# A change to a kernel

A Trainium2 kernel in Tile for eight cores. Each change is traced through the code before it is run; then its result is given, and at the end why.

## The inputs

From the reference program:

~~~python
D_MODEL = 1024
BATCH = 1
SEQ = 512
DEPTH = 2
HEAD_DIM = 64
BLK = 128
GRID_W = 64
WIN_HEADS = 4
WIN_KV_HEADS = 2
WINDOW = 128
MLA_HEADS = 4
MLA_Q_RANK = 256
MLA_KV_RANK = 128
MLA_NOPE = 64
MLA_ROPE = 32
MLA_V = 64
AX_HEADS = 4
AX_KV_HEADS = 2
DIFF_HEADS = 4
DIFF_QK = 32
DIFF_V = 64
A_COLS = (WIN_HEADS + 2 * WIN_KV_HEADS) * HEAD_DIM
B_COLS = MLA_Q_RANK + MLA_KV_RANK + MLA_ROPE
C_COLS = (AX_HEADS + 2 * AX_KV_HEADS) * HEAD_DIM
D_COLS = DIFF_HEADS * (4 * DIFF_QK + DIFF_V)
N_IN = A_COLS + B_COLS + C_COLS + D_COLS
D_MIX = WIN_HEADS * HEAD_DIM + MLA_HEADS * MLA_V + AX_HEADS * HEAD_DIM + DIFF_HEADS * DIFF_V
D_FF = 2816
ROPE_BASE = 10000.0
NORM_EPS = 1e-5
NEG_INF = -1e30
kernel_name = "hybrid_parallel_heads_deepnorm_encoder"
_drawn_inputs = setup_float32
def setup_float32(seed: int = 0) -> dict:
    key = jax.random.key(0)
    ks = jax.random.split(key, 20)
    f32 = jnp.float32
    beta = (8 * DEPTH) ** -0.25
    def nrm(k, shape, scale):
        return jax.random.normal(k, shape, f32) * scale
    return {
        "x": nrm(ks[0], (BATCH, SEQ, D_MODEL), 1.0),
        "w_in": nrm(ks[1], (DEPTH, D_MODEL, N_IN), D_MODEL ** -0.5),
        "win_sink": nrm(ks[2], (DEPTH, WIN_HEADS), 0.5),
        "mla_q_norm": 1.0 + nrm(ks[3], (DEPTH, MLA_Q_RANK), 0.02),
        "mla_w_uq": nrm(ks[4], (DEPTH, MLA_Q_RANK, MLA_HEADS * (MLA_NOPE + MLA_ROPE)), MLA_Q_RANK ** -0.5),
        "mla_kv_norm": 1.0 + nrm(ks[5], (DEPTH, MLA_KV_RANK), 0.02),
        "mla_w_ukv": nrm(ks[6], (DEPTH, MLA_KV_RANK, MLA_HEADS * (MLA_NOPE + MLA_V)), MLA_KV_RANK ** -0.5),
        "ax_q_norm": 1.0 + nrm(ks[7], (DEPTH, HEAD_DIM), 0.02),
        "ax_k_norm": 1.0 + nrm(ks[8], (DEPTH, HEAD_DIM), 0.02),
        "diff_lambda": nrm(ks[9], (DEPTH, 4, DIFF_QK), 0.1),
        "diff_subln": 1.0 + nrm(ks[10], (DEPTH, DIFF_V), 0.02),
        "w_out": nrm(ks[11], (DEPTH, D_MIX, D_MODEL), beta * D_MIX ** -0.5),
        "ffn_w_gu": nrm(ks[12], (DEPTH, 2, D_MODEL, 2 * D_FF), D_MODEL ** -0.5),
        "ffn_w_down": nrm(ks[13], (DEPTH, 2, D_FF, D_MODEL), beta * D_FF ** -0.5),
        "ln_g": 1.0 + nrm(ks[14], (DEPTH, 3, D_MODEL), 0.02),
        "ln_b": nrm(ks[15], (DEPTH, 3, D_MODEL), 0.02),
    }
def setup_float32(seed=0):
    import zlib
    import numpy as np
    out = dict(_drawn_inputs(seed))
    spreads = {}
    factors = {'win_sink': 8.0,
     'mla_q_norm': 8.0,
     'mla_kv_norm': 8.0,
     'ax_q_norm': 8.0,
     'ax_k_norm': 8.0,
     'diff_lambda': 4.214,
     'diff_subln': 8.0}
    for name, (base, spread) in spreads.items():
        noise = np.random.default_rng([zlib.crc32(name.encode()), seed]).standard_normal(out[name].shape)
        drawn = base * np.exp(spread * noise) if base else spread * noise
        out[name] = __import__('jax').numpy.asarray(drawn.astype(out[name].dtype))
    for name, factor in factors.items():
        out[name] = (out[name] * factor).astype(out[name].dtype)
    return out
def setup_inputs():
    return {k: jnp.asarray(v).astype(jnp.bfloat16) for k, v in setup_float32(0).items()}
~~~

## The kernel

This version passes the check below. Parts that the changes do not touch are left out, as marked.

~~~python
import math
import ml_dtypes
import numpy as np
import concourse.bass as bass
from concourse import mybir
F32 = mybir.dt.float32
F16 = mybir.dt.float16
BF16 = mybir.dt.bfloat16
ACT = mybir.ActivationFunctionType
OP = mybir.AluOpType
AX = mybir.AxisListType
NCORE = 8
GROUPS = [list(range(NCORE))]
S = 512
D = 1024
DFF = 2816
FF = DFF // NCORE
OWN = S // NCORE
NCH = 2
CT = OWN // NCH
CN = CT * NCORE
KT = D // 128
# ... lines 23 to 34 left out
def _host_tables():
# ... lines 36 to 49 left out
    for r in range(NCORE):
        sl = slice(r * OWN, (r + 1) * OWN)
# ... lines 52 to 73 left out
    cb = np.zeros((128, 9, 128), np.float32)
# ... lines 75 to 84 left out
    cb[0, 8] = 1.0
# ... lines 86 to 92 left out
class Kern:
# ... lines 94 to 96 left out
        self.const = es(tc.sbuf_pool(name="const", bufs=1))
# ... lines 98 to 102 left out
    def pbig(self):
        return self.big.tile([128, 512], F32, name="pb", tag="pb")
# ... lines 105 to 112 left out
    def exchange(self, dst, src, **kw):
        with self.tc.collective(replica_groups=GROUPS, shared_outs=[dst], sems=1) as cc:
            inc = cc.remote_dma_broadcast_einops(dst, src, remote_sem=cc.sems[0], **kw)
            cc.wait_inc(cc.sems[0], inc, acquire=[dst])
    def constants_a(self):
        nc = self.nc
        self.tabs = _host_tables()
        self.idb = self.const.tile([128, 128], BF16, name="idb")
# ... lines 121 to 123 left out
    def constants_b(self):
        nc, ins = self.nc, self.ins
        dist_a, dist_d, rope, sel, c16, cb = self.tabs
# ... lines 127 to 130 left out
        self.cb = self.const.tile([128, 9, 128], BF16, name="cb")
        self.c16 = self.const.tile([128, 7, 128], F16, name="c16")
        self.tab_a = self.const.tile([64, 512], BF16, name="tab_a")
        self.tab_d = self.const.tile([64, 512], F16, name="tab_d")
        self.rope = self.const.tile([128, 4, OWN], F32, name="rope")
        self.sel = self.const.tile([128, 4, 2, 96], F16, name="sel")
        self.vec = vec = self.const.tile([128, 128], BF16, name="vec")
        self.row = row = self.const.tile([1, 264], BF16, name="row")
# ... lines 139 to 149 left out
        load(self.cb[:].rearrange("p a b -> p (a b)"), nc.inline_tensor(cb, name="tab_cb")[:, :])
# ... lines 151 to 153 left out
        load(self.tab_d[:], nc.inline_tensor(dist_d, name="tab_dd")[bass.ds(pid * OWN, OWN), :])
        load(self.sel[:].rearrange("p a b c -> p (a b c)"), nc.inline_tensor(sel, name="tab_sel")[:, :])
        self.ident = self.c16[:, 0, :]
        self.ident_half = self.c16[:, 1, :]
        self.stack = self.c16[:, 2, 0:64]
        self.epsb = self.const.tile([128, 1], F32, name="epsb")
        nc.vector.memset(self.epsb[:], EPS)
# ... lines 161 to 168 stand in the diff
        nc.vector.tensor_copy(vb[:], pv[:])
        vt = self.const.tile([128, 128], F32, name="vt")
        nc.vector.tensor_copy(vt[:], vb[:])
        self.vt = vt
        pr = self.psmall()
        nc.tensor.matmul(pr[:, 0:4], self.cb[:, 5, :], vb[:, 102:106], start=True, stop=True)
        vr = self.const.tile([128, 4], F32, name="vr")
        nc.vector.tensor_copy(vr[:], pr[:, 0:4])
        self.axt = []
        for l in range(2):
            a = self.const.tile([128, 4, OWN], F32, name=f"axt{l}")
            for j in range(2):
# ... lines 181 to 183 left out
                nc.vector.tensor_scalar(a[:, 2 * j, :], self.rope[:, 2, :], gc, sc, OP.mult, OP.mult)
                nc.vector.tensor_scalar(a[:, 2 * j + 1, :], self.rope[:, 3, :], gr, sc, OP.mult, OP.mult)
            self.axt.append(a)
        pb = self.psmall()
        nc.tensor.matmul(pb[:, 0:264], self.cb[0:1, 8, :], row[:], start=True, stop=True)
        bc = self.const.tile([128, 264], F32, name="bc")
        nc.vector.tensor_copy(bc[:], pb[:, 0:264])
        sink = self.const.tile([128, 2], F32, name="sink")
# ... lines 192 to 194 left out
        nsink = self.const.tile([128, 2], F32, name="nsink")
        nc.vector.tensor_scalar(nsink[:], sink[:], -1.0, None, OP.mult)
        self.sink, self.nsink = sink, nsink
        lp = bc[:, 8:264].rearrange("p (l a b d) -> p l a b d", l=2, a=2, b=2)
        pr_ = self.const.tile([128, 2, 2, 32], F32, name="lamprod")
        nc.vector.tensor_tensor(pr_[:], lp[:, :, :, 0, :], lp[:, :, :, 1, :], OP.mult)
        ls = self.const.tile([128, 2, 2], F32, name="lamsum")
        nc.vector.tensor_reduce(out=ls[:], in_=pr_[:], axis=AX.X, op=OP.add)
        le = self.const.tile([128, 2, 2], F32, name="lamexp")
        nc.scalar.activation(le[:], ls[:], ACT.Exp)
        lamv = self.const.tile([128, 2], F32, name="lamv")
        sub = self.const.tile([128, 2], F32, name="sublng")
# ... lines 207 to 214 left out
    def evac_on(self, which, out, in_):
        if which:
            self.nc.scalar.copy(out, in_)
        else:
            self.nc.vector.tensor_copy(out, in_)
# ... lines 220 to 275 left out
    def prep_small(self, l, w):
# ... lines 277 to 289 left out
        uv = self.wp.tile([128, 256], BF16, name=f"uv{l}", tag="uv")
# ... lines 291 to 300 left out
    def warm(self, n):
        ps = self.psmall()
        for _ in range(n):
            self.nc.tensor.matmul(ps[:], self.zero[:, 0:128], self.zero[:], start=True, stop=True)
    def prep_rot(self, l, w):
        nc = self.nc
        rot = self.rot
        sv = w["in"][:, :, 896:1312].rearrange("p k (a h e) -> p k a h e", h=2, e=16)
        dv = rot[:, :, 32:448].rearrange("p k (a h e) -> p k a h e", h=2, e=16)
        for k in range(KT):
            for h in range(2):
                nc.vector.tensor_copy(dv[:, k, :, h, :], sv[:, k, :, 1 - h, :])
        nc.vector.tensor_copy(rot[:, :, 0:32], w["in"][:, :, 896:928])
        w["rot"] = rot
# ... lines 315 to 318 left out
    def start_x2(self):
        nc = self.nc
        self.X = self.new_x()
# ... lines 322 to 324 left out
        xs = []
# ... lines 326 to 331 left out
    def new_xs(self, c):
        return self.act.tile([128, KT, CT], F16, name="xs", tag=f"xs{c}", bufs=1)
    def gather_x(self, c, xs):
        xg = self.act.tile([128, NCORE, KT * CT], F16, name="xg", tag=f"xg{c}", bufs=1)
        self.exchange(xg[:], xs[:].rearrange("p k t -> p (k t)"), repeat="R p f -> S p R f")
        return xg
    def new_x(self):
        return [self.act.tile([128, KT, CT], F32, name="X", tag=f"X{c}") for c in range(NCH)]
    def gu(self, xg, W, h, m):
        nc = self.nc
        m0, mn = FFM[m]
        xv = xg[:].rearrange("p r (k t) -> p r k t", k=KT)
# ... lines 344 to 350 left out
        sl = self.act.tile([128, CN], F32, name="sl", tag="sl")
# ... lines 352 to 355 left out
    def down(self, W, h, ys, mps):
        nc = self.nc
        for mp in mps:
            pd = self.pbig()
            for mm in range(2):
                m = 2 * mp + mm
                for kk, (k0, kn) in enumerate(FFM):
                    nc.tensor.matmul(pd[:, mm * CN:(mm + 1) * CN], W[1][0:kn, kk, m * 128:(m + 1) * 128], h[0:kn, kk, :],
                                     start=(kk == 0), stop=(kk == 2))
            self.evac_on(mp % 2, ys[:, :, 2 * mp:2 * mp + 2, :].rearrange("p s m t -> p m s t"),
                         pd[:].rearrange("p (m s t) -> p m s t", m=2, s=NCORE))
    def scatter(self, ys):
        rv = self.act.tile([128, NCORE, KT * CT], F16, name="rv", tag="rv")
        self.exchange(rv[:], ys[:].rearrange("p s m t -> p s (m t)"), rearrange="R p S f -> S p R f")
        return rv
    def red(self, rv, c):
        p = self.psmall()
        for r in range(NCORE):
            self.nc.tensor.matmul(p[:, 0:KT * CT], self.ident_half, rv[:, r, :], start=(r == 0), stop=(r == NCORE - 1))
        return self.ln_begin(p[:, 0:KT * CT].rearrange("p (k t) -> p k t", k=KT), c)
    def ln_begin(self, y, c):
        nc, T = self.nc, CT
        z = self.act.tile([128, KT, T], F32, name="z", tag="z")
        nc.vector.scalar_tensor_tensor(z[:], self.X[c][:], ALPHA, y, OP.mult, OP.add)
        sb = self.act.tile([128, 2, KT, T], BF16, name="sb", tag="sb")
        nc.scalar.activation(sb[:, 1], z[:], ACT.Square)
        nc.vector.tensor_copy(sb[:, 0], z[:])
        return z, sb
    def ln_stats(self, st):
        nc, T = self.nc, CT
        z, sb = st
        ps = self.psmall()
        for k in range(KT):
            nc.tensor.matmul(ps[:, 0:2 * T], self.cb[:, 1, :], sb[:, :, k, :], start=(k == 0), stop=(k == KT - 1))
        return z, ps
    def ln_fin(self, st, c, l, i, Xn, out16, xl=None):
        nc, T = self.nc, CT
        z, ps = st
        sv = self.act.tile([128, 3, T], F32, name="st", tag="st")
        bt = lambda a: a.unsqueeze(1).to_broadcast([128, KT, T])
        li = (l * 3 + i) * KT
        bg = lambda o: self.vt[:, o + li:o + li + KT].unsqueeze(2).to_broadcast([128, KT, T])
        nc.scalar.activation(sv[:, 0, :], ps[:, 0:T], ACT.Square)
        zc = self.act.tile([128, KT, T], F32, name="zc", tag="zc")
        nc.vector.tensor_tensor(zc[:], z[:], bt(ps[:, 0:T]), OP.subtract)
        nc.vector.tensor_tensor(sv[:, 1, :], ps[:, T:2 * T], sv[:, 0, :], OP.subtract)
        self.rsqrt(sv[:, 2, :], sv[:, 1, :])
        nc.vector.tensor_tensor(zc[:], zc[:], bg(0), OP.mult)
        nc.vector.tensor_tensor(zc[:], zc[:], bt(sv[:, 2, :]), OP.mult)
        nc.vector.tensor_tensor(out16, zc[:], bg(48), OP.add)
        if Xn is not None:
            nc.vector.tensor_tensor(Xn[c][:], zc[:], bg(48), OP.add)
        if xl is not None:
            nc.vector.tensor_tensor(xl, Xn[c][:], out16, OP.subtract)
# ... lines 410 to 416 stand in the diff
        ys = [self.act.tile([128, NCORE, KT, CT], F16, name="ys", tag="ys") for _ in range(2)]
# ... lines 418 to 423 stand in the diff
        self.pump(next(pm), self.gu(xg[1], W, h[1], 0))
        self.down(W, h[0], ys[0], range(4))
        rv0 = self.scatter(ys[0])
        if mid is not None:
            mid()
        self.pump(next(pm), self.gu(xg[1], W, h[1], 1))
# ... lines 430 to 451 stand in the diff
        pQ = [None, None]
        B = {}
        def proj(p, slot, c, c0, w_, lo, o=None):
            n = KT * (2 if lo else 1)
            i = 0
            o = slot * T + c * CT if o is None else o
            for part in ((xh, xl) if lo else (xh,)):
                for k in range(KT):
                    nc.tensor.matmul(p[:, o:o + CT], w_[:, k, c0:c0 + 128], part[c][:, k, :],
                                     start=(i == 0), stop=(i == n - 1))
                    i += 1
# ... lines 463 to 470 stand in the diff
            for slot, c0 in enumerate((0, 128, 1440, 1568)):
                proj(pQ[c], slot, c, c0, win, False, slot * CT)
        def proj_q2(c):
            for slot, c0, ww, lo in ((4, 512, win, True), (5, 640, win, True), (6, 928, win, False), (7, 1056, win, False),
                                     (8, 64, rot, False), (9, 192, rot, False)):
                proj(pQ[c], slot, c, c0, ww, lo, slot * CT)
# ... lines 477 to 479 left out
        sq_ = lambda c, a, b: pQ[c][:, a * CT:b * CT]
        def scaled(n, out, in_, sc):
            nc.scalar.mul(out, in_, sc)
        def q_ad(c):
            n = 0
            for g in range(2):
                ps_ = slice(64 * g, 64 * g + 64)
                for i in range(2):
                    scaled(n, QA[c][ps_, g, i, :], pQ[c][64 * i:64 * i + 64, g * CT:(g + 1) * CT], 0.125)
                    n += 1
            for hh in range(2):
                for m in range(2):
                    ps_ = slice(64 * hh + 32 * m, 64 * hh + 32 * m + 32)
# ... lines 493 to 500 stand in the diff
            B["sqq", c], B["cqs", c] = sqq, cqs
        def q_sq2(c):
            cqs = B["cqs", c]
            for k in range(2):
                g_ = self.vt[:, 96 + 2 * l + k:97 + 2 * l + k]
                nc.vector.scalar_tensor_tensor(cqs[:, 1, k, :], sq_(c, 4 + k, 5 + k), g_, cqs[:, 0, k, :], OP.mult, OP.subtract)
        def q_stats(c):
            sqq = B["sqq", c]
            ps = self.psmall()
            for k in range(2):
                nc.tensor.matmul(ps[:, 0:CT], self.cf[:, 0, :], sqq[:, k, :], start=(k == 0), stop=(k == 1))
            nc.tensor.matmul(ps[:, CT:3 * CT], self.cf[:, 2, :], sqq[:, 2:4, :], start=True, stop=True)
            rq = m1.tile([128, 3, CT], F32, name="rq", tag=f"rq{c}")
            self.rsqrt(rq[:].rearrange("p a t -> p (a t)"), ps[:, 0:3 * CT])
            B["rq", c] = rq
        def q_axial(c):
            c1 = m1.tile([128, 2, CT], F32, name="c1", tag=f"c1{c}")
            c2 = m1.tile([128, 2, CT], F32, name="c2", tag=f"c2{c}")
            b2 = lambda a: a[:, C[c]].unsqueeze(1).to_broadcast([128, 2, CT])
            v2 = lambda a: a.rearrange("p (i t) -> p i t", i=2)
            nc.vector.tensor_tensor(c1[:], v2(sq_(c, 6, 8)), b2(axt[:, 0, :]), OP.mult)
            nc.vector.tensor_tensor(c2[:], v2(sq_(c, 8, 10)), b2(axt[:, 1, :]), OP.mult)
            nc.vector.tensor_tensor(c1[:], c1[:], c2[:], OP.add)
            B["c1", c] = c1
        def q_axial2(c):
            c1, rq = B["c1", c], B["rq", c]
            for g in range(2):
                ps_ = slice(64 * g, 64 * g + 64)
                for i in range(2):
                    pi = slice(64 * i, 64 * i + 64)
                    nc.vector.tensor_tensor(QC[c][ps_, g, i, :], c1[pi, g, :], rq[pi, 1 + g, :], OP.mult)
        def q_up(c):
            cqs = B["cqs", c]
            pU = self.psmall()
            for slot in range(4):
                n = 0
                for part in range(2):
                    for k in range(2):
                        nc.tensor.matmul(pU[:, slot * CT:(slot + 1) * CT], w["uqr"][:, k, slot, :], cqs[:, part, k, :],
                                         start=(n == 0), stop=(n == 3))
                        n += 1
            B["pU", c] = pU
        def q_up2(c):
            rq, pU = B["rq", c], B["pU", c]
            scB = 96.0 ** -0.5
            qn = m1.tile([128, 2, CT], F32, name="qn", tag=f"qn{c}")
            nc.vector.scalar_tensor_tensor(qn[:], pU[:, 0:2 * CT].rearrange("p (a t) -> p a t", a=2), scB,
                                           rq[:, 0:1, :].to_broadcast([128, 2, CT]), OP.mult, OP.mult)
            qr = m1.tile([128, 3, CT], F32, name="qr", tag=f"qr{c}")
            nc.vector.tensor_tensor(qr[:, 0, :], pU[:, 2 * CT:3 * CT], self.rope[:, 0, C[c]], OP.mult)
            nc.vector.tensor_tensor(qr[:, 1, :], pU[:, 3 * CT:4 * CT], self.rope[:, 1, C[c]], OP.mult)
            nc.vector.tensor_tensor(qr[:, 0, :], qr[:, 0, :], qr[:, 1, :], OP.add)
            nc.vector.scalar_tensor_tensor(qr[:, 2, :], qr[:, 0, :], scB, rq[:, 0, :], OP.mult, OP.mult)
            B["qn", c], B["qr", c] = qn, qr
        def q_split(c):
            qn, qr = B["qn", c], B["qr", c]
            for i in range(2):
                ps_ = slice(64 * i, 64 * i + 64)
                nc.scalar.copy(QN[c][ps_, 0, :, i, :], qn[ps_])
            qrs = m1.tile([128, 2, CT], F16, name="qrs", tag=f"qrs{c}")
            nc.scalar.copy(qrs[:, 0, :], qr[:, 2, :])
            B["qrs", c] = qrs
        def q_split2(c):
            qn, qr, qrs = B["qn", c], B["qr", c], B["qrs", c]
            for i in range(2):
                ps_ = slice(64 * i, 64 * i + 64)
                nc.vector.tensor_tensor(QN[c][ps_, 1, :, i, :], qn[ps_], QN[c][ps_, 0, :, i, :], OP.subtract)
            nc.vector.tensor_tensor(qrs[:, 1, :], qr[:, 2, :], qrs[:, 0, :], OP.subtract)
        def q_absorb(c):
            pA = self.psmall()
            for hp in range(2):
                for part in range(2):
                    nc.tensor.matmul(pA[:, hp * 64:(hp + 1) * 64], w["ukt"][:, hp, :],
                                     QN[c][:, part, hp, :, :], start=(part == 0), stop=(part == 1))
            qrs = B["qrs", c]
            for h in range(4):
# ... lines 577 to 625 stand in the diff
        rk = m1.tile([128, 2, T], F32, name="rk")
        self.rsqrt(rk[:].rearrange("p a t -> p (a t)"), ps[:, 0:2 * T])
        ck = m1.tile([128, T], F32, name="ck")
        kr = m1.tile([32, 3, T], F32, name="kr")
        nc.vector.tensor_tensor(kr[:, 0, :], pB[0:32, T:2 * T], self.rope[0:32, 0, :], OP.mult)
        nc.vector.tensor_tensor(kr[:, 1, :], pB[32:64, T:2 * T], self.rope[32:64, 1, :], OP.mult)
        nc.vector.tensor_tensor(kr[:, 2, :], kr[:, 0, :], kr[:, 1, :], OP.add)
        cc = m1.tile([128, 2, T], F32, name="ckc")
        nc.vector.tensor_tensor(cc[:, 0, :], sl(pB, 3), axt[:, 2, :], OP.mult)
        nc.vector.tensor_tensor(cc[:, 1, :], sl(pB, 4), axt[:, 3, :], OP.mult)
        nc.vector.tensor_tensor(cc[:, 0, :], cc[:, 0, :], cc[:, 1, :], OP.add)
        nc.vector.scalar_tensor_tensor(ck[:], sl(pB, 0), self.vt[:, 100 + l:101 + l], rk[:, 0, :], OP.mult, OP.mult)
        nc.scalar.copy(KS2[:, 1, :], ck[:])
        nc.scalar.copy(KS2[0:32, 3, :], kr[:, 2, :])
        nc.scalar.copy(KS2[32:64, 3, :], kr[:, 2, :])
        nc.vector.tensor_tensor(KS2[:, 0, :], cc[:, 0, :], rk[:, 1, :], OP.mult)
        nc.vector.tensor_tensor(KS2[:, 2, :], ck[:], KS2[:, 1, :], OP.subtract)
        krl = m1.tile([32, T], F16, name="krl")
        nc.vector.tensor_tensor(krl[:], kr[:, 2, :], KS2[0:32, 3, :], OP.subtract)
        nc.vector.tensor_copy(KS2[64:96, 3, :], krl[:])
        KA2 = m1.tile([128, NCORE, 4 * T], F16, name="KA2")
# ... lines 647 to 676 stand in the diff
                nc.tensor.matmul(s[:], lt, rh, start=(n == 0), stop=(n == len(mms) - 1))
            return s
        def softmax(s, sink=False):
            nm = self.act.tile([128, 4], F32, name="nm", tag="nm", bufs=4)
            nc.vector.tensor_reduce(out=nm[:, 0:1], in_=s[:], axis=AX.X, op=OP.max, negate=True)
            if sink:
                nc.vector.tensor_tensor(nm[:, 0:1], nm[:, 0:1], self.nsink[:, l:l + 1], OP.min)
            p = self.act.tile([128, 512], F16, name="p", tag="p", bufs=4)
            ex = nc.scalar.activation(p[:], s[:], ACT.Exp, bias=nm[:, 0:1], accum_out=nm[:, 1:2])
            self.pump(next(pm), ex)
# ... lines 687 to 689 left out
        def diag(rl):
            dg = self.act.tile([128, 128], F16, name="dg", tag="dg", bufs=3)
            nc.vector.tensor_scalar(dg[:], self.ident, rl, None, OP.mult)
            return dg
        def S(kind, c, t=0):
            fl = lambda a: a.rearrange("p a b q -> p (a b q)")
            if kind == "A":
                s = scores([(fl(QA[c][:]), kv1[:, 0]), (self.cb[0:64, 6 + c, :], self.tab_a[:])])
            elif kind == "D":
                s = scores([(fl(QD[c][:, t]), kv1[:, 1 + t]), (self.c16[0:64, 3 + 2 * c + t, :], self.tab_d[:])])
            elif kind == "C":
                s = scores([(fl(QC[c][:]), kv2[:, 0])])
            else:
                QB, QBr = B["QB", c], B["QBr", c]
                s = scores([(QB[:, 0], kv2[:, 1]), (QB[:, 0], kv2[:, 2]), (QB[:, 1], kv2[:, 1]),
                            (QBr[:], kv2[0:96, 3])])
            B[kind, c, t] = s
        def M(kind, c, t=0):
            B[kind, c, t] = softmax(B[kind, c, t], kind == "A")
        def G(kind, c, t=0):
            p, nm = B[kind, c, t]
            if kind == "A":
                nc.vector.tensor_tensor(nm[:, 1:2], nm[:, 1:2], nm[:, 3:4], OP.add)
            nc.vector.reciprocal(nm[:, 2:3], nm[:, 1:2])
            rl = nm[:, 2:3]
            if kind == "D":
                dg = self.act.tile([128, 64], F16, name="dgd", tag="dgd", bufs=3)
                nc.vector.tensor_scalar(dg[:], self.stack, rl, self.lamv[:, l:l + 1], OP.mult, OP.mult)
            else:
                dg = diag(rl)
            B[kind, c, t] = (p, dg)
        def P(kind, c, e):
# ... lines 722 to 728 left out
            else:
                p, dg = B[kind, c, 0]
                for j in range(4):
                    nc.tensor.matmul(pt[:, j * 128:(j + 1) * 128], p[:, j * 128:(j + 1) * 128], dg[:], start=True, stop=True)
            PT = self.act.tile([128, 512], F16, name="PT", tag="PT", bufs=3)
            self.evac_on(e, PT[:], pt[:])
            B[kind, c, "PT"] = PT
        def O(kind, c):
            PT = B[kind, c, "PT"]
            o = self.psmall()
            if kind in "AC":
                vc, k0 = (0, 0) if kind == "A" else (128, 4)
                for j in range(4):
                    nc.tensor.matmul(o[:, 0:128], VA[:, j, vc:vc + 128], PT[:, j * 128:(j + 1) * 128], start=(j == 0), stop=(j == 3))
                for g in range(2):
                    ps_ = slice(64 * g, 64 * g + 64)
                    self.evac_on(0, OT[c][ps_, k0:k0 + 2, :], o[ps_, g * 64:g * 64 + 64].rearrange("p (i t) -> p i t", i=2))
                return
            for t in range(2):
                for j in range(4):
                    if kind == "D":
                        lt, rh = VA[:, j, 256 + 128 * t:384 + 128 * t], PT[:, t * 256 + j * 64:t * 256 + j * 64 + 64]
                    else:
                        lt, rh = B["VB"][:, j, t * 128:t * 128 + 128], PT[:, j * 128 + t * 64:j * 128 + t * 64 + 64]
                    nc.tensor.matmul(o[:, t * 64:t * 64 + 64], lt, rh, start=(j == 0), stop=(j == 3))
            ov = o[:, 0:128].rearrange("p (t i q) -> p t i q", t=2, i=2)
            for i in range(2):
                ps_ = slice(64 * i, 64 * i + 64)
                dst = OD[c][ps_, :, :] if kind == "D" else OT[c][ps_, 2:4, :]
                self.evac_on(0, dst, ov[ps_, :, i, :])
            if kind == "D":
                B["od", c] = True
                sqd = m1.tile([128, 2, CT], BF16, name="sqd", tag=f"sqd{c}")
                nc.scalar.activation(sqd[:], OD[c][:], ACT.Square)
                B["sqd", c] = sqd
        def subln(c):
            ps = self.psmall()
            nc.tensor.matmul(ps[:, 0:2 * CT], self.cb[:, 4, :], B["sqd", c][:], start=True, stop=True)
            rd = m1.tile([128, 2, CT], F32, name="rd", tag=f"rd{c}")
            self.rsqrt(rd[:].rearrange("p a t -> p (a t)"), ps[:, 0:2 * CT])
            B["rd", c] = rd
# ... lines 770 to 785 stand in the diff
                for k in range(8):
# ... lines 787 to 826 stand in the diff
                f()
            for f in qact.get(n, ()):
                f()
        st1 = self.ln_stats(wout(1))
        self.ln_fin(st1, 1, l, 1, Xn, xs[1][:])
        xg1 = self.gather_x(1, xs[1])
        self.X = Xn
        return [xg0, xg1]
    def store(self, c, xb):
        nc = self.nc
        on = self.act.tile([CT, D], BF16, name="on", tag=f"on{c}", bufs=1)
        pt = self.big.tile([CT, D], BF16, name="pto", tag="pb")
        for k in range(KT):
            nc.tensor.transpose(pt[:, k * 128:(k + 1) * 128], xb[:, k, :], self.ident_b)
        for e in range(2):
            self.evac_on(e, on[:, e * 512:(e + 1) * 512], pt[:, e * 512:(e + 1) * 512])
        og = self.wp.tile([CT, NCORE, D], BF16, name="og", tag=("wo", "gu0")[c])
        self.exchange(og[:], on[:], repeat="R p f -> S p R f")
        o = self.out[0].rearrange("(r c p) n -> c p r n", r=NCORE, c=NCH)
        nc.sync.dma_start(out=o[c], in_=og[:])
    def run(self, es):
        nc = self.nc
        self.queue = []
        self.zero = self.const.tile([128, 512], BF16, name="zero")
        nc.vector.memset(self.zero[:], 0.0)
        self.W = {}
# ... lines 853 to 855 left out
        self.W[0, 0] = self.load_ffn(0, 0)
        self.pump(4)
        xs = self.start_x2()
        self.constants_b()
        self.pump(9)
        self.m1 = es(self.tc.sbuf_pool(name="mix", bufs=1))
        self.rot = self.wp.tile([128, KT, 512], BF16, name="rot")
        mk = lambda n, shape: [self.const.tile([128] + shape, F16, name=f"{n}{c}") for c in range(2)]
# ... lines 864 to 867 left out
        self.KS2 = self.const.tile([128, 4, OWN], F16, name="KS2")
        nc.vector.memset(self.KS2[96:128, 3, :], 0.0)
        for t in self.QN + self.QA + self.QC + self.QD:
            nc.vector.memset(t[:], 0.0)
        nc.vector.memset(self.rot[:, :, 448:512], 0.0)
        ET = mybir.EngineType
        with self.tc.manual_schedule(engines={ET.PE, ET.Activation, ET.DVE}):
            self.warm(10)
            self.body(xs)
# ... lines 877 to 905 stand in the diff
    from contextlib import ExitStack
    with ExitStack() as stack:
        k = Kern(tc, ins, outs, stack.enter_context)
        k.run(stack.enter_context)
~~~

## The check

Each version is built for the chip and then run in the instruction-level simulator with its race detector on. The run must end, and the outputs must be finite and agree with the reference within bounds. A version can fail by a data race, a semaphore race, a deadlock, NaN or inf, wrong values, a read of memory that it has not written, or a refusal by the build. The simulator fills memory that was never written with NaN and refuses most reads of bytes that still belong to an earlier tile. Tile gives a tile its slot at its first write; tiles of one tag take their slots in the order in which the code first writes them, while other ready work may be reordered; a deadlock over slots is found when the kernel is built. The race detector takes semaphore waits and drains, with what follows from them, as order. Queue order serves between TensorE's matmuls and transposes, except in the row-tile case below; on another engine it does not order a compute instruction's write after an earlier compute instruction's read, whatever the distance. It also counts as data races, when nothing orders them, two engines on one PSUM bank and 32-partition quadrant, reads included; two matmuls from different row tiles of one tiling mode into one bank and quadrant; and two Pool instructions in which different Q7 cores both read or both write the same 16 partitions, the cores being counted from each operand's start partition. A wait on an engine's compute instruction covers its earlier compute instructions. Most reads of SBUF or PSUM bytes last written under another tensor's name are refused, padding included.

## Change 1, to the kernel above

~~~diff
--- before.py
+++ after.py
@@ -161,8 +161,8 @@
     def constants_c(self):
         nc, ins = self.nc, self.ins
         vec, row = self.vec, self.row
-        self.cf = self.const.tile([128, 3, 128], F32, name="cf")
-        nc.vector.tensor_copy(self.cf[:], self.cb[:, 2:5, :])
+        self.cf = self.const.tile([128, 3, 128], F16, name="cf")
+        nc.vector.tensor_scalar(self.cf[:], self.cb[:, 2:5, :], 256.0, None, OP.mult)
         pv = self.small.tile([128, 128], BF16, name="pv", tag="ps")
         nc.tensor.transpose(pv[:], vec[:], self.ident_b)
         vb = self.const.tile([128, 128], BF16, name="vb")
@@ -410,7 +410,7 @@
     def rsqrt(self, y, v):
         self.nc.scalar.activation(y, v, ACT.Ln, bias=self.epsb[:, 0:1])
         self.nc.scalar.activation(y, y, ACT.Exp, scale=-0.5)
-    def ffn_phase(self, l, i, xg, pumps, mid=None):
+    def ffn_phase(self, l, i, xg, pumps, first, mid=None, between=None):
         nc = self.nc
         W = self.W[l, i]
         h = [self.act.tile([128, 3, CN], F16, name="h", tag="h") for _ in range(2)]
@@ -418,6 +418,8 @@
         pm = iter(pumps)
         for m in range(3):
             mk = self.gu(xg[0], W, h[0], m)
+            if between is not None:
+                between(m)
             self.pump(next(pm), self.gu_first if (l, i) == (0, 0) else mk)
         if (l, i) == (0, 0):
             self.constants_c()
@@ -430,22 +432,25 @@
         self.pump(next(pm), self.gu(xg[1], W, h[1], 2))
         self.ln_tables()
         st = self.red(rv0, 0)
-        self.down(W, h[1], ys[1], range(2))
-        st = self.ln_stats(st)
-        self.down(W, h[1], ys[1], range(2, 4))
-        rv1 = self.scatter(ys[1])
-        return st, rv1
+        self.down(W, h[1], ys[1], range(1))
+        first(self.ln_stats(st))
+        self.down(W, h[1], ys[1], range(1, 4))
+        return self.scatter(ys[1])
     def mid(self, l, w):
         self.prep_small(l, w)
+        if l:
+            self.prep_rot(l, w)
+    def new_xh(self):
+        m1 = self.m1
+        return ([m1.tile([128, KT, CT], F16, name="xh", tag=f"xh{c}") for c in range(2)],
+                [m1.tile([128, KT, CT], F16, name="xl", tag=f"xl{c}") for c in range(2)])
     def ln_tables(self):
         self.nc.scalar.preload_act_table_set("natural_log_exp_and_others")
-    def mixers(self, l, w, st, rv1, Xn):
+    def mixers(self, l, w, rv1, Xn, xh, xl):
         nc = self.nc
         T = OWN
         m1 = self.m1
         win = w["in"]
-        xh = [m1.tile([128, KT, CT], F16, name="xh", tag=f"xh{c}") for c in range(2)]
-        xl = [m1.tile([128, KT, CT], F16, name="xl", tag=f"xl{c}") for c in range(2)]
         xv = m1.tile([128, KT, T], F16, name="xv")
         C = [slice(0, CT), slice(CT, 2 * CT)]
         pK, pB = self.pbig(), self.pbig()
@@ -463,8 +468,9 @@
         def proj_k1(c):
             for slot, c0 in enumerate((256, 1696, 1824)):
                 proj(pK, slot, c, c0, win, False)
-        def proj_k2(c):
-            for slot, c0, ww, lo in ((0, 768, win, True), (3, 1184, win, False), (4, 320, rot, False), (1, 0, rot, True)):
+        def proj_k2(c, which=range(4)):
+            ks = ((0, 768, win, True), (3, 1184, win, False), (4, 320, rot, False), (1, 0, rot, True))
+            for slot, c0, ww, lo in (ks[i] for i in which):
                 proj(pB, slot, c, c0, ww, lo)
         def proj_q1(c):
             pQ[c] = self.pbig()
@@ -493,8 +499,8 @@
                     scaled(n, QD[c][ps_, :, hh, m, :], pQ[c][ps_, 2 * CT:4 * CT].rearrange("p (t q) -> p t q", t=2), scD)
                     n += 1
         def q_sq(c):
-            sqq = m1.tile([128, 4, CT], F32, name="sqq", tag=f"sqq{c}")
-            nc.scalar.activation(sqq[:].rearrange("p a t -> p (a t)"), sq_(c, 4, 8), ACT.Square)
+            sqq = m1.tile([128, 4, CT], F16, name="sqq", tag=f"sqq{c}")
+            nc.scalar.activation(sqq[:].rearrange("p a t -> p (a t)"), sq_(c, 4, 8), ACT.Square, scale=1.0 / 16)
             cqs = m1.tile([128, 2, 2, CT], F16, name="cqs", tag=f"cqs{c}")
             for k in range(2):
                 nc.scalar.mul(cqs[:, 0, k, :], sq_(c, 4 + k, 5 + k), self.vt[:, 96 + 2 * l + k:97 + 2 * l + k])
@@ -577,49 +583,48 @@
                 for part in range(2):
                     nc.tensor.matmul(pA[0:96, 128 + h * CT:128 + (h + 1) * CT], self.sel[:, h, part, :], qrs[:, part, :],
                                      start=(part == 0), stop=(part == 1))
+            B["pA", c] = pA
+        def q_absorb1(c):
+            pA = B["pA", c]
             QB = m1.tile([128, 2, 128], F16, name="QB", tag=f"QB{c}")
             nc.scalar.copy(QB[:, 0, :], pA[:, 0:128])
             QBr = m1.tile([96, 128], F16, name="QBr", tag=f"QBr{c}")
             nc.scalar.copy(QBr[:], pA[0:96, 128:256])
-            B["QB", c], B["QBr", c], B["pA", c] = QB, QBr, pA
+            B["QB", c], B["QBr", c] = QB, QBr
         def q_absorb2(c):
             QB = B["QB", c]
             nc.vector.tensor_tensor(QB[:, 1, :], B["pA", c][:, 0:128], QB[:, 0, :], OP.subtract)
-        self.ln_fin(st, 0, l, 0, Xn, xh[0][:], xl[0][:])
-        self.prep_rot(l, w)
+        if l == 0:
+            self.prep_rot(l, w)
         rot = w["rot"]
         proj_k1(0)
+        st = self.red(rv1, 1)
         proj_q1(0)
-        st = self.red(rv1, 1)
-        proj_k2(0)
+        proj_k2(0, (0, 1))
         st = self.ln_stats(st)
+        proj_k2(0, (2, 3))
         proj_q2(0)
         self.ln_fin(st, 1, l, 0, Xn, xh[1][:], xl[1][:])
         self.X = Xn
         q_sq(0)
         for c in range(2):
             nc.gpsimd.tensor_copy(xv[:, :, C[c]], xh[c][:])
+        q_sq2(0)
+        q_stats(0)
         proj_k1(1)
         sl = lambda p, a, b=None: p[:, a * T:(b or a + 1) * T]
         KS1 = m1.tile([128, 3, T], F16, name="KS1")
         KS2 = self.KS2
         VS = m1.tile([64, 512], F16, name="VS")
-        sqk = m1.tile([128, 2, T], F32, name="sqk")
+        sqk = m1.tile([128, 2, T], F16, name="sqk")
         nc.scalar.copy(KS1[:].rearrange("p a t -> p (a t)"), sl(pK, 0, 3))
         KA1 = m1.tile([128, NCORE, 3 * T], F16, name="KA1")
         self.exchange(KA1[:], KS1[:].rearrange("p a t -> p (a t)"), repeat="R p f -> S p R f")
-        q_sq2(0)
-        q_stats(0)
-        q_ad(0)
         proj_k2(1)
+        nc.scalar.activation(sqk[:, 0, :], sl(pB, 0), ACT.Square, scale=1.0 / 16)
+        nc.scalar.activation(sqk[:, 1, :], sl(pB, 3), ACT.Square, scale=1.0 / 16)
+        q_up(0)
         self.prep_ukt(w)
-        nc.scalar.activation(sqk[:, 0, :], sl(pB, 0), ACT.Square)
-        nc.scalar.activation(sqk[:, 1, :], sl(pB, 3), ACT.Square)
-        q_up(0)
-        q_axial(0)
-        q_up2(0)
-        q_split(0)
-        proj_q1(1)
         ps = self.psmall()
         nc.tensor.matmul(ps[:, 0:T], self.cf[:, 1, :], sqk[:, 0, :], start=True, stop=True)
         nc.tensor.matmul(ps[:, T:2 * T], self.cf[:, 2, :], sqk[:, 1, :], start=True, stop=True)
@@ -647,30 +652,14 @@
         self.exchange(KA2[:], KS2[:].rearrange("p a t -> p (a t)"), repeat="R p f -> S p R f")
         kv1 = KA1[:].rearrange("p r (a j e) -> p a j r e", a=3, j=4)
         kv2 = KA2[:].rearrange("p r (a j e) -> p a j r e", a=4, j=4)
-        proj_q2(1)
-        q_ad(1)
-        q_sq(1)
-        q_axial2(0)
-        q_split2(0)
-        q_sq2(1)
-        q_axial(1)
-        pV = self.pbig()
-        for c0, n, o in ((384, 128, 0), (1952, 256, 256), (1312, 128, 128)):
-            for k in range(KT):
-                nc.tensor.matmul(pV[0:64, o:o + n], xv[:, k, :], win[:, k, c0:c0 + n], start=(k == 0), stop=(k == KT - 1))
-        q_stats(1)
-        q_absorb(0)
-        q_up(1)
-        nc.vector.tensor_copy(VS[:], pV[0:64, :])
-        VA = m1.tile([128, 4, 512], F16, name="VA")
-        self.exchange(VA[:], VS[:], repeat="R (j p) c -> S (R p) j c", sizes={"j": 4, "p": 16})
         wo = self.load_out(l)
         self.W[l, 1] = self.load_ffn(l, 1)
         if l == 0:
             self.W[1, 0] = self.load_ffn(1, 0)
+        VA = m1.tile([128, 4, 512], F16, name="VA")
         OT = [m1.tile([128, 8, CT], F16, name="OT", tag=f"OT{c}") for c in range(2)]
         OD = [m1.tile([128, 2, CT], F32, name="OD", tag=f"OD{c}") for c in range(2)]
-        pm = iter((2, 2, 2, 1, 1, 1, 1, 1, 1, 1))
+        pm = iter((2, 2, 2, 2, 2, 2, 2, 1, 1, 1))
         def scores(mms):
             s = self.pbig()
             for n, (lt, rh) in enumerate(mms):
@@ -770,16 +759,19 @@
         def subln2(c):
             rd = B["rd", c]
             nc.vector.scalar_tensor_tensor(OT[c][:, 6:8, :], OD[c][:], self.sub[:, l:l + 1], rd[:], OP.mult, OP.mult)
-        def v_b():
-            VB = m1.tile([128, 4, 256], F16, name="VB")
+        def v_ch():
             CH = m1.tile([128, 4, NCORE, 16], F16, name="CH")
-            nc.vector.tensor_copy(CH[:], kv2[:, 1])
+            nc.gpsimd.tensor_copy(CH[:], kv2[:, 1])
+            B["VB"] = m1.tile([128, 4, 256], F16, name="VB")
+            B["CH"] = CH
+        def v_mm():
             for jj in range(2):
                 pv = self.pbig()
                 for j in range(2):
-                    nc.tensor.matmul(pv[:, j * 256:(j + 1) * 256], CH[:, 2 * jj + j].rearrange("p r e -> p (r e)"), w["uv"][:], start=True, stop=True)
-                self.evac_on(jj, VB[:, 2 * jj:2 * jj + 2, :].rearrange("p a b -> p (a b)"), pv[:])
-            B["VB"] = VB
+                    nc.tensor.matmul(pv[:, j * 256:(j + 1) * 256], B["CH"][:, 2 * jj + j].rearrange("p r e -> p (r e)"), w["uv"][:], start=True, stop=True)
+                B["pv", jj] = pv
+        def v_ev(jj):
+            self.evac_on(jj, B["VB"][:, 2 * jj:2 * jj + 2, :].rearrange("p a b -> p (a b)"), B["pv", jj][:])
         def wout(c):
             po = self.psmall()
             for m in range(KT):
@@ -787,40 +779,64 @@
                     nc.tensor.matmul(po[:, m * CT:(m + 1) * CT], wo[:, k, m * 128:(m + 1) * 128], OT[c][:, k, :],
                                      start=(k == 0), stop=(k == 7))
             return self.ln_begin(po[:, 0:KT * CT].rearrange("p (m t) -> p m t", m=KT), c)
+        proj_q1(1)
+        proj_q2(1)
+        q_ad(0)
+        q_axial(0)
+        q_up2(0)
+        q_split(0)
+        S("A", 0)
+        S("D", 0, 0)
+        q_ad(1)
+        q_sq(1)
+        q_axial2(0)
+        q_split2(0)
+        M("A", 0)
+        q_sq2(1)
+        pV = self.pbig()
+        for c0, n, o in ((384, 128, 0), (1952, 256, 256), (1312, 128, 128)):
+            for k in range(KT):
+                nc.tensor.matmul(pV[0:64, o:o + n], xv[:, k, :], win[:, k, c0:c0 + n], start=(k == 0), stop=(k == KT - 1))
+        q_stats(1)
+        q_absorb(0)
+        q_up(1)
+        M("D", 0, 0)
+        nc.vector.tensor_copy(VS[:], pV[0:64, :])
+        q_axial(1)
+        self.exchange(VA[:], VS[:], repeat="R (j p) c -> S (R p) j c", sizes={"j": 4, "p": 16})
         tiles = [("A", 0, 0), ("D", 0, 0), ("D", 0, 1), ("C", 0, 0), ("B", 0, 0),
                  ("D", 1, 0), ("D", 1, 1), ("C", 1, 0), ("A", 1, 0), ("B", 1, 0)]
         N = len(tiles)
         F = lambda f, c: (lambda: f(c))
+        q_absorb1(0)
         q_absorb2(0)
+        v_ch()
         W_ = lambda n: (lambda: self.warm(n))
-        qdve = {0: [F(q_up2, 1)], 1: [F(q_axial2, 1)], 3: [F(q_split2, 1)],
-                5: [F(q_absorb2, 1)], 7: [F(subln2, 0)], 11: [F(subln2, 1)]}
-        qact = {1: [F(q_split, 1)]}
-        qpe = {0: [W_(4)], 1: [W_(2)], 3: [v_b], 4: [F(q_absorb, 1)], 6: [F(subln, 0)], 10: [F(subln, 1)]}
+        qdve = {0: [F(q_up2, 1)], 1: [F(q_axial2, 1)], 3: [F(q_split2, 1), F(v_ev, 0)],
+                6: [F(q_absorb2, 1)], 7: [F(subln2, 0)], 11: [F(subln2, 1)]}
+        qact = {1: [F(q_split, 1)], 3: [F(v_ev, 1)], 5: [F(q_absorb1, 1)]}
+        qpe = {0: [W_(3)], 1: [W_(2)], 2: [v_mm], 4: [F(q_absorb, 1)], 6: [F(subln, 0)], 10: [F(subln, 1)]}
         first = lambda tile: tile[0] == "D" and tile[2] == 0
-        S(*tiles[0])
         for n in range(N + 3):
-            if n + 1 < N:
+            if n == 8:
+                st0 = wout(0)
+            if 1 <= n and n + 1 < N:
                 S(*tiles[n + 1])
-            if n < N:
+            if 2 <= n < N:
                 M(*tiles[n])
             if n >= 3 and not first(tiles[n - 3]):
                 O(*tiles[n - 3][:2])
             for f in qdve.get(n, ()):
                 f()
-            if n == 8:
-                st0 = wout(0)
             if n == 9:
                 st0 = self.ln_stats(st0)
                 Xn = self.new_x()
                 xs = [self.new_xs(c) for c in range(2)]
-            if 1 <= n <= N and n != 10:
+            if 1 <= n <= N:
                 G(*tiles[n - 1])
             if n == 9:
                 self.ln_fin(st0, 0, l, 1, Xn, xs[0][:])
                 xg0 = self.gather_x(0, xs[0])
-            if n == 10:
-                G(*tiles[n - 1])
             if 2 <= n < N + 2 and not first(tiles[n - 2]):
                 P(tiles[n - 2][0], tiles[n - 2][1], n < 9 or n % 2)
             for f in qpe.get(n, ()):
@@ -877,29 +893,39 @@
     def body(self, xs):
         xg = [self.gather_x(c, xs[c]) for c in range(2)]
         w = self.load_in(0)
+        between = None
         for l in range(2):
-            st, rv1 = self.ffn_phase(l, 0, xg, (99, 0, 0, 0, 0, 0) if l == 0 else (2, 2, 1, 0, 99, 0),
-                                     mid=lambda: self.mid(l, w))
-            xg = self.mixers(l, w, st, rv1, self.new_x())
+            xh, xl = self.new_xh()
+            Xn = self.new_x()
+            rv1 = self.ffn_phase(l, 0, xg, (99, 0, 0, 0, 0, 0) if l == 0 else (2, 2, 99, 0, 0, 0),
+                                 lambda st: self.ln_fin(st, 0, l, 0, Xn, xh[0][:], xl[0][:]),
+                                 mid=lambda: self.mid(l, w), between=between)
+            xg = self.mixers(l, w, rv1, Xn, xh, xl)
             if l == 0:
                 w = self.load_in(1)
-            st, rv1 = self.ffn_phase(l, 1, xg, (2, 2, 2, 0, 2, 1))
-            if l == 0:
                 Xn = self.new_x()
                 xs = [self.new_xs(c) for c in range(2)]
-                self.ln_fin(st, 0, l, 2, Xn, xs[0][:])
-                xg0 = self.gather_x(0, xs[0])
-                self.warm(10)
-                st = self.ln_stats(self.red(rv1, 1))
-                self.ln_fin(st, 1, l, 2, Xn, xs[1][:])
-                xg = [xg0, self.gather_x(1, xs[1])]
-                self.X = Xn
+                xg2 = [None, None]
+                def first(st):
+                    self.ln_fin(st, 0, 0, 2, Xn, xs[0][:])
+                    xg2[0] = self.gather_x(0, xs[0])
+                rv1 = self.ffn_phase(l, 1, xg, (2, 2, 2, 0, 2, 2), first)
+                st = [None]
+                def between(m):
+                    if m == 0:
+                        st[0] = self.red(rv1, 1)
+                    elif m == 1:
+                        st[0] = self.ln_stats(st[0])
+                        self.ln_fin(st[0], 1, 0, 2, Xn, xs[1][:])
+                        xg2[1] = self.gather_x(1, xs[1])
+                        self.X = Xn
+                xg = xg2
             else:
                 xb = [self.act.tile([128, KT, CT], BF16, name="xb", tag="xb") for _ in range(2)]
-                self.ln_fin(st, 0, l, 2, None, xb[0][:])
-                st = self.red(rv1, 1)
+                rv1 = self.ffn_phase(l, 1, xg, (99, 0, 0, 0, 0, 0),
+                                     lambda st: self.ln_fin(st, 0, 1, 2, None, xb[0][:]))
                 self.store(0, xb[0])
-                st = self.ln_stats(st)
+                st = self.ln_stats(self.red(rv1, 1))
                 self.ln_fin(st, 1, l, 2, None, xb[1][:])
                 self.store(1, xb[1])
 def kernel(tc, ins, outs):
~~~

### Trace

1. Hunks in diff order.
 - `constants_c`: `cf` becomes F16 `[128, 3, 128]`, scaled by 256.
 - `ffn_phase`: new callbacks `first` and `between`; `between(m)` runs after each of the three chunk-0 `gu` calls. `down` of chunk 1 is split 1 + 3, with `first(self.ln_stats(st))` in between. It returns only the scatter.
 - `mid` runs `prep_rot` for l = 1. `new_xh` makes the `xh0/xh1/xl0/xl1` tiles outside `mixers`, whose signature changes.
 - `proj_k2` gets a selector. `sqq` and `sqk` become F16 with Square scale 1/16.
 - `q_absorb` is split; `pA` (PSUM) lives until `q_absorb1`/`q_absorb2`. `prep_rot`, `red`, `q_*` and the V projection move.
 - `v_b` splits into `v_ch` (Pool copy), `v_mm` (two `pb` tiles) and `v_ev`.
 - The attention loop schedule: tiles 0 and 1 get S and M early; `st0 = wout(0)` moves up.
 - `body`: `Xn` is made before the phase, and `between` defers chunk 1 of the layer-0 final norm into the next layer's first FFN.

2. Does the F16 scaling keep values? `sqq` holds (x/16)² = x²/256 and `cf` holds 256·cb, so the product is unchanged. Mean weights such as 1/256, 1/128 and 1/64 would become 1, 2 and 4; the lines filling `cb` are left out. F16 overflow in `sqq` needs |x| above about 4096, while projections of a normalised x with D_MODEL^-0.5 weights are of order 1 to 10. Both matmul operands are F16. The three users, `cf[:,0]`, `cf[:,1]` and `cf[:,2]`, are all fed by `sqq` or `sqk`, both of which changed. Consistent.

3. Is `v_ch` legal? `nc.gpsimd.tensor_copy(CH[:], kv2[:, 1])` reads KA2 and writes CH, both SBUF. The Trainium skill's PSUM page forbids Pool only on PSUM. CH is written before `v_mm` reads it at n = 2, and VB is filled by `v_ev(0)` and `v_ev(1)` at n = 3. The first read of VB is `O("B", 0)` at n = 7 (tile 4). Legal.

4. Loop coverage of S and M. S: tiles 0 and 1 come before the loop, then `1 <= n` gives tiles 2 to 9. M: tiles 0 and 1 come before the loop, then n = 2..9. G at n = 1..10 covers tiles 0..9; P at n = 2..11; O at n = 3..12. `S("B", 0)` at n = 3 needs `B["QB", 0]`, set by `q_absorb1(0)` before the loop. `S("B", 1)` at n = 8 needs `q_absorb1(1)` at n = 5 and `q_absorb2(1)` at n = 6, whose matmuls are issued at n = 4. All present. `wout(0)` at n = 8 reads OT[0]: A at n = 3, C at n = 6, B at n = 7, and D through `subln2(0)` at n = 7. Complete.

5. Can the `pb` slots form a cycle? The pool's count is left out. Taking four as a trial, the first writes run pK, pB, pQ0, pQ1, sA, sD, pV. sA takes pK's slot after the KS1 copy, sD takes pB's after the KS2 arithmetic, and pV takes pQ0's after `q_axial(0)`. Those readers are written earlier than the taker. At n = 3 the order sC, ptA, pv0, pv1, sB makes sB wait for the copy out of ptA, which is written before sB. No cycle shows under that count; the true count is unseen.

6. `first` for l = 0, i = 0: `ln_fin(st, 0, l, 0, Xn, xh[0][:], xl[0][:])` runs inside `ffn_phase(0, 0)`, while l is 0 and `Xn` is the list just made; call it X1. `mixers` receives the same X1, writes X1[1] and sets `self.X = Xn`. Inside, its own `Xn` (X2) takes over at n = 9, and `self.X` is X2 at the end. Sound.

7. The second phase of l = 0: `Xn = self.new_x()` binds X3 in `body`. `first(st)` is called inside `ffn_phase(0, 1)`, so it writes X3[0] and xs[0], then gathers xg2[0]. `between` is only defined here; it is called later, in `ffn_phase(1, 0)`.

8. Which objects does the deferred `between` use? It is nested in `body` and names `rv1`, `st`, `xs`, `xg2` and `Xn`; Python reads each at call time from `body`'s variables.
 - `rv1`: reassigned only after `ffn_phase(1, 0)` returns, so it is still the layer-0 scatter.
 - `xs`: not rebound for l = 1.
 - `xg2`: `xg = xg2` is the same list, and `xg[1]` is first indexed after the m loop, when `between(1)` has filled it. So the None entry is not met.
 - `st`: still the one-element list; the l = 1 lambda's `st` is a parameter.
 - `Xn`: the l = 1 trip starts with `xh, xl = self.new_xh()` and `Xn = self.new_x()`, which rebinds the same variable to X4 before the phase starts.

9. Following X4. `between(0)` runs `self.red(rv1, 1)`, reading `self.X[1]` = X2[1], which is right. `between(1)` runs `ln_fin(st[0], 1, 0, 2, Xn, xs[1][:])` with `Xn` = X4. It writes X4[1], not X3[1], and then `self.X = Xn` makes `self.X` X4. X3[0], holding the chunk-0 residual, is now reached by no name that is used later.

10. Next reader of `self.X[0]`: still in `ffn_phase(1, 0)`, `st = self.red(rv0, 0)` calls `ln_begin(..., 0)`, which does `scalar_tensor_tensor(z[:], self.X[c][:], ALPHA, y, ...)` with c = 0, so it reads X4[0]. Who has written X4[0]? The only writer of chunk 0 is `first(self.ln_stats(st))`, the l = 1 lambda `ln_fin(st, 0, l, 0, Xn, ...)`, which comes after this `red` and consumes its z. So the first write of X4[0] follows, and depends on, its first read.

11. Could an older tile's bytes serve by luck? Tag `X0` holds X3[0], but X4[0] is a separate tile that gets its slot only at its first write. At the read it has no slot; even with an address, the bytes would be unwritten or another tile's, and the simulator refuses both. For chunk 1, X4[1] is written by `between(1)`, read by `red(rv1, 1)` in `mixers`, then rewritten, so it is numerically right; only chunk 0 breaks.

12. Could the break appear as a deadlock instead? The read of X4[0] precedes its write in the code, so there is no earlier write for it to wait on. A slot cycle would need the scheduler to hold a first write for a slot that only later work frees, which no printed line shows. An unwritten-tile read is the plainer form.

13. Remaining places: `new_xh` tiles are written by `ln_fin` before `proj_k1(0)`. `prep_rot` precedes the use of `w["rot"]` in both layers. The else branch of `body` passes Xn = None to its final `ln_fin` calls, skipping the X write. No second fault is established.

14. Ranking: the late-bound `Xn` is certain on every schedule, since it is settled while Python traces the kernel. Layer 1's first FFN reads the residual tile for chunk 0 before anything writes it. The forecast is a failure by a read of memory that was never written, with a build-time refusal or a slot deadlock as lesser possibilities.

Verdict before the run: it reads memory that it has not written, or goes out of bounds (chance of passing: 4 in 100).

### Result

The version read memory that it had not written, or went out of bounds.

~~~text
concourse.bass_interp.WorkerFailure: Worker process crashed during simulation: 1 (exit code 1), 2 (exit code 1), 3 (exit code 1), 4 (exit code 1), 5 (exit code 1), 6 (exit code 1), 7 (exit code 1), 8 (exit code 1)
Worker 1 raised RuntimeError: Attempt to read data for sbuf tensor X_1931 (id: 209) accessed memory that's potentially conflicting with
- X_1492 (line 339, id: 164)
~~~

## Trying a fix

Steps 8 to 10 found it. Line 339 is the return of `new_x`; `X_1931` (id 209) is likely X4[0], read unwritten by `red(rv0, 0)`, and `X_1492` (id 164) likely an older residual on those bytes. `between` must keep X3, so `Xn` is bound at its definition.

~~~diff
--- before.py
+++ after.py
@@ -912,5 +912,5 @@
                 rv1 = self.ffn_phase(l, 1, xg, (2, 2, 2, 0, 2, 2), first)
                 st = [None]
-                def between(m):
+                def between(m, Xn=Xn):
                     if m == 0:
                         st[0] = self.red(rv1, 1)
~~~

The default freezes X3 before layer 1 rebinds `Xn`. `between(1)` then completes X3, whose chunk 0 `first` already wrote, and `red(rv0, 0)` reads it. X4 stays reserved for the next norm and is first written after that read. `rv1`, `xs` and `st` still name the right objects when `between` runs. X3 lives longer beside X4, but two slots per tag suffice. The left-out pool counts and the moved attention stages could still hide a second fault. Chance of passing: 82 in 100.

The patched version passed the check.

The pass bears out the cause; the patched version was not run on a chip. Binding `Xn` cures the fault and keeps the deferral that the change set out to make. The pass does not show that "two slots per tag suffice": the count is a guess at left-out lines. "X3 lives longer beside X4" is false: each chunk of X4 is first written only after the last read of the same chunk of X3. No other place needs mending.

## Why change 1 failed

The check's rule decides the case: most reads of bytes that still belong to an earlier tile are refused, and this one was. Before the change, both chunks of the layer-0 result were written and `self.X = Xn` was done inside the l = 0 trip, before anything could rebind `Xn`.

What a chip would read depends on the slot that the new chunk-0 tile is given, and the slot count of its tag is left out: in the slot of the tile that `first` filled, the bytes could still be the layer-0 result; in any other slot the residual would be wrong.

The trace in hindsight. Steps 8 to 10 decided it, and they hold.

Step 5 is false in "At n = 3 the order sC, ptA, pv0, pv1, sB": `S(*tiles[n + 1])` issues C at n = 2, where `P` of tile 0 and `v_mm` also run; only sB falls at n = 3. That no cycle shows there still stands.

Step 5 is also false in "the first writes run pK, pB, pQ0, pQ1": `proj_q1(0)` stands before `proj_k2(0, (0, 1))`, so pQ0 is first written before pB. Under its count of four, the readers of pQ0 and pB are still written earlier than sD and pV.

Step 13 is false for chunk 1 in "`new_xh` tiles are written by `ln_fin` before `proj_k1(0)`": `xh[1]` and `xl[1]` are written after it, by the `ln_fin` that follows `proj_q2(0)`, and before their first readers outside `ln_fin`, the copy into `xv` for `xh[1]` and `proj_k2(1)` for `xl[1]`.

Step 5 also rested on a guessed count of four `pb` slots, and step 2 on left-out lines that fill `cb`. The first run settles step 12: the build ended and the simulator refused a read, so no slot deadlock came first. The patched version passed with step 2's scaling and the code that step 5 reads unchanged, which removes those doubts for the simulator.

To carry over. When a step is deferred through a nested function into a later loop trip, check each outer name it uses for rebinding before the call, and check that every chunk of the installed residual list has been written before its first read.
